# A change to a kernel

A Trainium2 kernel in raw Bass. Each change is traced through the code before it is run; then its result is given, and at the end why.

## The inputs

From the reference program:

~~~python
D_MODEL = 1024
BATCH = 1
SEQ = 512
DEPTH = 2
EPS = 1e-6
RWKV_HEADS = 8
RWKV_HEAD_DIM = 64
RWKV_DIM = RWKV_HEADS * RWKV_HEAD_DIM
DECAY_LORA = 64
AAA_LORA = 64
GATE_LORA = 160
RWKV_IN = 3 * RWKV_DIM + DECAY_LORA + AAA_LORA + GATE_LORA
GN_EPS = 64e-5
MLA_HEADS = 4
MLA_NOPE = 64
MLA_ROPE = 32
MLA_QK = MLA_NOPE + MLA_ROPE
MLA_V = 64
MLA_DIM = MLA_HEADS * MLA_V
Q_LORA = 192
KV_LORA = 128
MLA_IN = Q_LORA + KV_LORA + MLA_ROPE
ROPE_THETA = 10000.0
Q_BLOCK = 128
GMLP_GROUPS = 4
GMLP_GROUP_DIM = 64
GMLP_DIM = GMLP_GROUPS * GMLP_GROUP_DIM
CHUNK = 128
GMLP_IN = 2 * GMLP_DIM
N_IN = RWKV_IN + MLA_IN + GMLP_IN
D_MIX = RWKV_DIM + MLA_DIM + GMLP_DIM
MEM_TOKENS = 256
MEM_HEADS = 4
MEM_HEAD_DIM = 64
MEM_DIM = MEM_HEADS * MEM_HEAD_DIM
N_GROUPS = 4
EXPERTS_PER_GROUP = 8
N_EXPERTS = N_GROUPS * EXPERTS_PER_GROUP
TOP_K = 2
D_EXPERT = 512
MOE_BLOCK = 128
kernel_name = 'hybrid_rwkv7_mla_gmlp_memxattn_hmoe'
~~~

The reference program's inputs, by name, type and shape:

~~~text
x: float32 [1, 512, 1024]
mem: float32 [1, 256, 1024]
positions: int32 [1, 512]
norm_mix_g: float32 [2, 1024]
w_in: float32 [2, 1024, 2688]
shift_mu: float32 [2, 1824]
rwkv_w0: float32 [2, 512]
rwkv_w_up: float32 [2, 64, 512]
rwkv_a0: float32 [2, 512]
rwkv_a_up: float32 [2, 64, 512]
rwkv_g_up: float32 [2, 160, 512]
rwkv_k_k: float32 [2, 512]
rwkv_k_a: float32 [2, 512]
rwkv_r_k: float32 [2, 8, 64]
rwkv_ln_g: float32 [2, 512]
rwkv_ln_b: float32 [2, 512]
mla_q_norm_g: float32 [2, 192]
mla_w_uq: float32 [2, 192, 384]
mla_kv_norm_g: float32 [2, 128]
mla_w_ukv: float32 [2, 128, 512]
mla_q_g: float32 [2, 96]
mla_k_g: float32 [2, 96]
gmlp_v_norm_g: float32 [2, 256]
gmlp_ws: float32 [2, 4, 128, 128]
gmlp_b: float32 [2, 4, 128]
w_out: float32 [2, 1024, 1024]
mem_norm_g: float32 [1024]
mem_w_kv: float32 [1024, 512]
mem_k_g: float32 [64]
norm_mem_g: float32 [2, 1024]
mem_w_q: float32 [2, 1024, 256]
mem_q_g: float32 [2, 64]
mem_w_o: float32 [2, 256, 1024]
norm_ffn_g: float32 [2, 1024]
moe_w_group: float32 [2, 1024, 4]
moe_b_group: float32 [2, 4]
moe_w_expert: float32 [2, 1024, 32]
moe_b_expert: float32 [2, 32]
moe_w1: float32 [2, 32, 1024, 512]
moe_w3: float32 [2, 32, 1024, 512]
moe_w2: float32 [2, 32, 512, 1024]
~~~

## The kernel

This version passes the check below. Parts that the changes do not touch are left out, as marked.

~~~python
import numpy as np
import concourse.bass as bass
from concourse import mybir
from contextlib import ExitStack
F32 = mybir.dt.float32
I32 = mybir.dt.int32
BF16 = mybir.dt.bfloat16
ALU = mybir.AluOpType
ACT = mybir.ActivationFunctionType
AX = mybir.AxisListType.X
P = 128
DEPTH, SEQ, D = 2, 512, 1024
NT = SEQ // P
KD = D // P
MEM = 256
RC = 4
RH, RN = 8, 64
C, NC = 64, 8
HEADS = 4
QK, NOPE, HALF = 96, 64, 16
# ... lines 21 to 23 left out
CAP = 64
# ... lines 25 to 47 left out
        self.sem, self.n = sem, 0
# ... lines 49 to 54 left out
def build(nc, xT_d, memT_d, pos_d, inv_d, colp_d, memcol_d, w_in_d, lora_d, gup_d, gup2_d, wuq_d, wukv_d, wsT_d,
          gb_d, w_out_d, wkv_d, wm_d, wr_d, br_d, we_d, out_d):
    ctx = ExitStack()
    with ctx:
# ... lines 59 to 73 left out
        def sem(name):
            stage.append(held[0].enter_context(nc.semaphore(name)))
            return stage[-1]
# ... lines 77 to 115 left out
        banks = ctx.enter_context(nc.psum_tensor("bank", [P, 8, 512], F32))
        B = [banks[:, i, :] for i in range(8)]
        xT = sb("xT", [P, KD, SEQ])
        hT = sb("hT", [P, KD, SEQ])
        ring = sb("ring", [P, 6, 4096])
        arena = sb("arena", [P, 10880])
        ident = sb("ident", [P, P])
# ... lines 123 to 127 left out
        before = sb("before", [P, P])
        mask4 = sb("mask4", [P, 4, P])
        mask3 = mask4[:, 0:2, :].rearrange("p a t -> p (a t)")[:, 0:3 * C].rearrange("p (m t) -> p m t", m=3)
        causal = sb("causal", [P, P])
# ... lines 132 to 138 left out
        epsc = sb("epsc", [P, 8])
# ... lines 140 to 158 left out
        ahead = sb("ahead", [P, 3072])
# ... lines 160 to 175 left out
        def ring_view(unit, first, n):
            return ring[:, unit, first:first + n]
# ... lines 178 to 181 left out
        def keep_busy(bank, n, w):
            for _ in range(n):
                nc.tensor.matmul(bank[:, 0:w], ident[:, :], mask4[:, 0:w // P, :], start=True, stop=True)
# ... lines 185 to 234 left out
        def root_by_tile(eng, out, src):
            for i in range(NT):
                rows = slice(32 * i, 32 * i + 32)
# ... lines 238 to 267 left out
        def token_root(eng, i, bank, means):
            eng.wait_ge(means, i + 1)
            eng.activation(rsx[:, i * P:(i + 1) * P], bank[:, 0:P], ACT.Sqrt,
                           bias=epsc[:, 0:1]).then_inc(s_rt, 1)
# ... lines 272 to 350 left out
        with nc.Block() as block:
# ... lines 352 to 477 left out
            def _(eng):
# ... lines 479 to 494 left out
                eng.activation(m_tok, B[1][:, 0:2], ACT.Sqrt, bias=epsc[:, 0:1]).then_inc(s_mrt, 1)
# ... lines 496 to 505 left out
                for i in range(2):
                    eng.wait_ge(s_mkv, 3 + i)
                    eng.activation(memV[:, i, :], B[2 + i][:, 0:MEM], ACT.Copy,
                                   scale=m_tok[:, i:i + 1]).then_inc(s_mev, 1)
# ... lines 510 to 543 left out
        s_vc, s_ac, s_gp = [ctx.enter_context(nc.semaphore(x)) for x in ("dve_order_l", "act_order_l", "pool_order_l")]
        vch, ach, gch = Chain(s_vc), Chain(s_ac), Chain(s_gp)
        for layer in range(DEPTH):
# ... lines 547 to 600 left out
            with nc.Block() as block:
# ... lines 602 to 660 left out
                def _(eng):
                    a = ach.on(eng)
                    def evict(n):
# ... lines 664 to 666 left out
                        if shifted:
# ... lines 668 to 670 left out
                            eng.activation(shp[:, m % 2, 1:SEQ + 1], B[n % 4][:, :], ACT.Copy).then_inc(s_pad, 1)
                        else:
                            eng.activation(dest[j][0:w, :], B[n % 4][0:w, :], ACT.Copy).then_inc(s_pad, 1)
# ... lines 674 to 685 left out
                    if not layer:
                        for c in range(2):
                            eng.activation(krs[:, c, :], B[6 + c][:, 0:MEM], ACT.Sqrt,
                                           bias=epsc[:, 0:1]).then_inc(s_kr, 1)
                        eng.wait_ge(s_x0, 1)
                        for i in range(NT):
                            eng.activation(rsx[:, i * P:(i + 1) * P], B[3][:, i * P:(i + 1) * P], ACT.Sqrt,
                                           bias=epsc[:, 0:1]).then_inc(s_rt, 1)
# ... lines 694 to 702 left out
                    for z in range(2):
                        for n in range(2):
                            c = 2 * z + n
                            eng.wait_ge(s_ap, c + 1)
                            eng.activation(X4[:, c, :], B[4 + 2 * n][:, :], ACT.Tanh, scale=0.5,
                                           bias=half0[:, 4 + c:5 + c]).then_inc(s_ta, 1)
                            eng.wait_ge(s_wp, c + 1)
                            eng.activation(X3[:, c, :], B[5 + 2 * n][:, :], ACT.Tanh, scale=0.5,
                                           bias=half0[:, c:c + 1]).then_inc(s_th, 1)
# ... lines 712 to 726 left out
                    eng.activation(flat(X6), flat(X6), ACT.Exp).then_inc(s_ex, 1)
                    eng.activation(flat(X2), flat(X5), ACT.Exp, scale=-1.0).then_inc(s_ex, 1)
                    evict(12)
                    eng.activation(flat(X3), flat(X5), ACT.Exp).then_inc(s_ex, 1)
                    eng.activation(fexp, fexp, ACT.Exp).then_inc(s_ex, 1)
                    evict(13)
                    eng.wait_ge(s_ex, 4)
                    for z in range(2):
                        eng.wait_ge(s_ea, z + 1)
                        for e in range(2):
                            eng.activation(a_half.rearrange("p (z m e) j -> p z e m j", z=2, e=2)[:, z, e],
                                           B[4 + 2 * z + e][:, :].rearrange("p (m j) -> p m j", j=64),
                                           ACT.Copy).then_inc(s_eac, 1)
# ... lines 740 to 749 left out
                    for i in range(NT):
                        eng.wait_ge(s_pj, NTILE + i + 1)
                        eng.activation(gv[:, i, :], B[(NTILE + i) % 4][:, 0:256], ACT.Copy)
                        eng.activation(kr[:, i, :], B[(NTILE + i) % 4][:, 256:288], ACT.Copy).then_inc(s_pad, 1)
                @block.vector
                def _(eng):
# ... lines 756 to 774 left out
                    eng.tensor_tensor(shp[:, 0, 1:SEQ + 1], B[0][:, :], rsx, ALU.mult).then_inc(s_pad, 1)
# ... lines 776 to 805 left out
                    eng.reciprocal(hf, hf).then_inc(s_b3, 1)
# ... lines 807 to 864 left out
                def _(eng):
# ... lines 866 to 891 left out
                    def early_a():
                        eng.wait_ge(s_ab, 2)
                        for z in range(2):
                            for m in range(RH):
                                q, cc = 4 * z + m // 2, m % 2
                                tok = slice(q * C, (q + 1) * C)
                                for e in range(2):
                                    rows = slice(64 * e, 64 * e + 64)
# ... lines 900 to 994 left out
            def recurrent_pe(eng):
                def products(q, b):
                    tok = tokens_of(q)
                    for cc in range(2):
                        for m, (lt, rt) in enumerate(((kT, AT), (BT, rT), (kT, rT))):
                            o = (3 * cc + m) * C
                            for e in range(2):
                                rows = slice(64 * e, 64 * e + 64)
# ... lines 1003 to 1038 left out
                def w_state(q):
                    eng.wait_ge(s_stc, q)
                    for cc in range(2):
                        for e in range(2):
                            rows = slice(64 * e, 64 * e + 64)
# ... lines 1044 to 1065 left out
                def out_state(q):
                    for cc in range(2):
                        for g in range(2):
                            for e in range(2):
                                rows, o = slice(64 * e, 64 * e + 64), P * cc + C * (q % 2)
# ... lines 1071 to 1073 left out
                def out_local(q, m, Z):
                    for cc in range(2):
                        for g, R in enumerate(HALVES):
                            for e in range(2):
                                rows, o, h = slice(64 * e, 64 * e + 64), P * cc + C * (q % 2), 2 * cc + e
# ... lines 1079 to 1082 left out
                def latent_means(b):
                    for i in range(NT):
                        t, rows = slice(i * P, (i + 1) * P), slice(32 * i, 32 * i + 32)
# ... lines 1086 to 1119 left out
                def fill_first(q):
# ... lines 1121 to 1126 left out
                    elif q == 3:
                        eng.wait_ge(s_gm, 16)
                        nc.tensor.transpose(B[6][:, 0:P], lat_rows, ident[:, :]).then_inc(s_lp, 1)
# ... lines 1130 to 1192 left out
            def recurrent_pool(eng):
                for pair in range(NC // 2):
                    eng.wait_ge(s_g4, 2 * pair + 2)
                    for x in (BT, kT):
                        t = x[:, :, 2 * pair:2 * pair + 2, :, :].rearrange("p c q g t -> p c (q g) t")
                        eng.tensor_tensor(t, t, fexp[:, :, 2 * pair:2 * pair + 2, :].rearrange("p c q g -> p c (q g)")
                                          .unsqueeze(3).to_broadcast([P, 2, 4, C]), ALU.mult).then_inc(s_sk, 1)
            def recurrent_act(eng):
                def flipped(name, pair, b):
                    dst = {"v": Vt, "b": Bt, "k": Kt}[name]
                    eng.wait_ge(s_tr, FLIPS[name, pair])
                    eng.activation(dst[:, 2 * pair:2 * pair + 2, :].rearrange("p q n -> p (q n)"), B[b][:, :],
                                   ACT.Copy).then_inc(s_tc, 1)
                def diagonal(z):
                    eng.wait_ge(s_x0, z + 1)
                    eng.activation(XU[:, 16 * z:16 * z + 16, 0:32], XUc[:, 16 * z:16 * z + 16, 0:32],
                                   ACT.Copy).then_inc(s_xe, 1)
                def ak_v_kept(pair, b):
# ... lines 1211 to 1213 left out
                    eng.activation(Wm[:, 2 * (pair % 2):2 * (pair % 2) + 2, :].rearrange("p q n -> p (q n)"),
                                   B[b][:, :], ACT.Copy).then_inc(s_wbc, 1)
                def u_kept(q):
                    eng.wait_ge(s_u, q + 1)
                    eng.activation(Um, B[0][:, 0:256], ACT.Copy).then_inc(s_uc, 1)
                def out_kept(pair):
                    eng.wait_ge(s_o, 2 * pair + 2)
                    eng.activation(rT[:, :, P * pair:P * pair + P].rearrange("p (g c) t -> p g c t", g=2),
                                   banks[:, 3:5, 0:256].rearrange("p g (c t) -> p g c t", c=2),
                                   ACT.Copy).then_inc(s_yc, 1)
# ... lines 1224 to 1238 left out
                eng.activation(gsq, gv.rearrange("p i (g n) -> p (i g) n", n=RN), ACT.Square).then_inc(s_la, 1)
# ... lines 1240 to 1254 left out
                eng.activation(lat, lat, ACT.Sqrt, bias=epsc[:, 0:1]).then_inc(s_la, 1)
                eng.wait_ge(s_lv, GMLP_SUMS)
                eng.activation(g_rs, g_rs, ACT.Sqrt, scale=1.0 / RN, bias=epsc[:, 0:1]).then_inc(s_la, 1)
# ... lines 1258 to 1264 left out
            def recurrent_dve(eng):
                v = vch.on(eng)
                def turned(z):
                    eng.wait_ge(s_li[z], 32)
                    for half in range(2):
                        m = slice(16 * z + 8 * half, 16 * z + 8 * half + 8)
# ... lines 1271 to 1273 left out
                def masked(q, b):
                    eng.wait_ge(s_g4, q + 1)
                    for e in range(2):
                        eng.tensor_tensor(big[:, q].rearrange("p (c e) m t -> p e c (m t)", e=2)[:, e],
                                          B[b + e][:, 0:6 * C].rearrange("p (c x) -> p c x", c=2),
                                          mask3.rearrange("p m t -> p (m t)").unsqueeze(1).to_broadcast(
                                              [P, 2, 3 * C]), ALU.mult).then_inc(s_gm, 1)
                def level_masked(z, b):
                    eng.wait_ge(s_t1, z + 1)
                    eng.tensor_tensor(T1c[:, 16 * z:16 * z + 16, :], B[b][:, :].rearrange("p (m t) -> p m t", t=32),
                                      lvl[:, :].unsqueeze(1).to_broadcast([P, 16, 32]), ALU.mult).then_inc(s_tm, 1)
                def level_added(z, b):
                    eng.wait_ge(s_u1, z + 1)
                    m = slice(16 * z, 16 * z + 16)
# ... lines 1288 to 1295 left out
                def state_faded(q):
                    f = fexp[:, :, q, :].rearrange("p c g -> p g c").unsqueeze(3).to_broadcast([P, 2, 2, RN])
# ... lines 1298 to 1339 left out
                eng.tensor_reduce(g_rs, gsq, AX, ALU.add).then_inc(s_lv, 1)
# ... lines 1341 to 1356 left out
                eng.reciprocal(lat, lat).then_inc(s_lv, 1)
                v(eng.reciprocal(g_rs, g_rs))
# ... lines 1359 to 1362 left out
                f = gv.rearrange("p i (g n) -> p (i g) n", n=RN)
                eng.tensor_tensor(f, f, g_rs.unsqueeze(2).to_broadcast([P, 16, RN]), ALU.mult).then_inc(s_lv, 1)
# ... lines 1365 to 1367 left out
                eng.tensor_tensor(k1, rope_k[0], rope_k[1], ALU.subtract)
                v(eng.tensor_tensor(k2, rope_k[2], rope_k[3], ALU.add))
                v(eng.tensor_tensor(kr_sq, kr[:, :, :], kr[:, :, :], ALU.mult))
                v(eng.tensor_reduce(kr_sum, kr_sq, AX, ALU.add))
# ... lines 1372 to 1388 stand in the diff
                      for z in range(4)]
            wsm = arena[:, 4864:5376].rearrange("p (g t) -> p g t", g=4)
            gbb = arena[:, 5888:6144].rearrange("p (c t) -> p c t", c=2)
# ... lines 1392 to 1401 stand in the diff
            wmo = ring_view(5, 2048, 2048).rearrange("p (k n) -> p k n", k=2)
            SC = float(QK) ** -0.5
            b_q = (B[5], B[6], B[7], B[0])
            b_k = (B[1], B[2], B[5], B[6])
# ... lines 1406 to 1449 stand in the diff
                eng.dma_start(wsm, wsT_d[lay].rearrange("a p g n -> p (a g) n")).then_inc(s_gw, 16)
                for half in range(2):
                    for c in range(2):
                        eng.dma_start(gbb[64 * half:64 * half + 64, c, :],
                                      gb_d[lay, 2 * c + half, :].broadcast_to([64, P])).then_inc(s_gb, 16)
                eng.wait_ge(s_gn7, RC)
                eng.dma_start(ring[:, 5, :], wm_d[lay].rearrange("a p n -> p (a n)")).then_inc(s_wm, 16)
                eng.wait_ge(s_go, RC)
                for z in range(2):
# ... lines 1459 to 1464 stand in the diff
                eng.tensor_tensor(wsm, wsm, mask4[:, 2:3, :].to_broadcast([P, 4, P]),
                                  ALU.mult).then_inc(s_ws, 1)
                eng.wait_ge(s_gb, 64)
                eng.wait_ge(s_ws, 1)
                for c in range(2):
                    eng.wait_ge(s_gm2, c + 1)
                    eng.tensor_tensor(hT[:, 6 + c, :], hT[:, 6 + c, :], uT[:, c, :], ALU.mult).then_inc(s_gmo, 1)
            def attention_pe(eng):
                def up_q(i):
                    t = slice(i * P, (i + 1) * P)
# ... lines 1475 to 1480 left out
                def gate(c):
                    nc.tensor.matmul(b_gate[c][:, :], gup_w[:, c * P:(c + 1) * P], gd, start=True, stop=False)
                    nc.tensor.matmul(b_gate[c][:, :], gup2_w[:, c * P:(c + 1) * P], sg2, start=False,
                                     stop=True).then_inc(s_gg, 1)
                def spread(c):
                    heads_given(b_spread[c], c, gn_rs).then_inc(s_gn7, 1)
                def flip_qk(src, h, bank):
                    for i in range(NT):
                        last = nc.tensor.transpose(bank[0:QK, i * P:(i + 1) * P], src[:, i, h, :], ident[:, :])
# ... lines 1490 to 1493 left out
                for c in range(RC):
# ... lines 1495 to 1497 left out
                eng.wait_ge(s_gn3, RC)
                heads_summed(B[4], gn_sq).then_inc(s_gn4, 1)
                up_q(2)
                eng.wait_ge(s_gn2, RC)
                gate(0)
                eng.wait_ge(s_gn5, 1)
                spread(0)
# ... lines 1505 to 1513 left out
                spread(1)
                eng.wait_ge(s_gx, 1)
                gate(1)
                eng.wait_ge(s_qn, 1)
                for h in range(HEADS):
                    if h < 3:
                        eng.wait_ge(s_upc, 4 + h)
                    else:
                        eng.wait_ge(s_go, 1)
                    flip_qk(q_sb, h, b_flip[h])
                eng.wait_ge(s_upc, 8)
                spread(2)
                gate(2)
                def mix(c):
                    eng.wait_ge((s_gx, s_go)[c], 2)
# ... lines 1529 to 1535 left out
                eng.wait_ge(s_ws, 1)
                eng.wait_ge(s_lv, GMLP_NORMED)
                mix(0)
                eng.wait_ge(s_qn, 2)
                for h in range(HEADS):
# ... lines 1541 to 1570 stand in the diff
                    eng.activation(gn_sq[:, c, :], B[c][:, :], ACT.Square).then_inc(s_gn3, 1)
                def keep(c):
                    eng.activation(rT[:, c, :], B[c][:, :], ACT.Copy).then_inc(s_gn2, 1)
                def q_out(i):
                    eng.wait_ge(s_up, i + 1)
                    eng.wait_ge(s_lv, FACTORS)
                    eng.activation(q_sb[:, i, :, :], b_q[i][:, 0:384].rearrange("p (h n) -> p h n", h=HEADS),
                                   ACT.Copy, scale=lat[:, 2 * i:2 * i + 1]).then_inc(s_upc, 1)
                def k_out(i):
                    eng.wait_ge(s_up, NT + i + 1)
# ... lines 1581 to 1587 stand in the diff
                    dst = (qT if z < 4 else kTm)[0:QK, z % 4, :]
                    eng.activation(dst, bank[0:QK, :], ACT.Copy,
                                   scale=col("q_g" if z < 4 else "k_g")[0:QK, :]).then_inc(s_qc, 1)
                eng.activation(small[:, 628:629], epsc[:, 0:1], ACT.Sqrt)
                square(0)
                keep(0)
                square(1)
                keep(1)
                square(2)
                square(3)
# ... lines 1598 to 1604 stand in the diff
                    q_out(i)
                eng.wait_ge(s_upc, 4)
                eng.activation(qk_sq, q_sb.rearrange("p i h n -> p (i h) n"), ACT.Square).then_inc(s_r1, 1)
                k_out(0)
# ... lines 1609 to 1615 stand in the diff
                eng.activation(k_sq, k_sb.rearrange("p i h n -> p (i h) n")[:, :, 0:NOPE],
                               ACT.Square).then_inc(s_r1, 1)
                for z in range(HEADS):
# ... lines 1619 to 1644 stand in the diff
                sin_b = sinT[:, :, :].unsqueeze(2).to_broadcast([P, NT, HEADS, HALF])
                def gn_scale(c):
                    eng.wait_ge(s_gn7, c + 1)
                    v(eng.scalar_tensor_tensor(out=gn_x[:, c, :], in0=rT[:, c, :], scalar=col("ln_g", c),
                                               in1=b_spread[c][:, :], op0=ALU.mult, op1=ALU.mult))
                    eng.sem_inc(s_gx, 1)
                def gn_shift(c):
                    v(eng.scalar_tensor_tensor(out=gn_x[:, c, :], in0=gn_x[:, c, :], scalar=col("ln_b", c),
                                               in1=bonus[:, c, :], op0=ALU.add, op1=ALU.add))
                def gn_gate(c):
                    eng.wait_ge(s_gg, c + 1)
                    eng.tensor_tensor(hT[:, c, :], gn_x[:, c, :], b_gate[c][:, :], ALU.mult).then_inc(s_go, 1)
                def gn_out(c):
                    gn_scale(c)
                    gn_shift(c)
                    gn_gate(c)
                def mix_out(c):
                    eng.wait_ge(s_sp, c + 1)
                    eng.wait_ge(s_gb, 64)
                    eng.scalar_tensor_tensor(out=hT[:, 6 + c, :].rearrange("p (n t) -> p n t", t=P),
                                             in0=b_mix[c][:, :].rearrange("p (n t) -> p n t", t=P),
                                             scalar=col("gv_g", c),
                                             in1=gbb[:, c:c + 1, :].to_broadcast([P, NT, P]),
                                             op0=ALU.mult, op1=ALU.add).then_inc(s_gm2, 1)
                eng.wait_ge(s_o, NC)
                eng.tensor_copy(k_sb[:, :, :, NOPE:QK], kr[:, :, :].unsqueeze(2).to_broadcast(
                    [P, NT, HEADS, 2 * HALF]))
                eng.wait_ge(s_gn4, 1)
                v(eng.tensor_scalar(gn_var, B[4][:, 0:P], 1.0 / RN, GN_EPS, ALU.mult, ALU.add))
                eng.reciprocal(gn_var, gn_var).then_inc(s_gn6, 1)
                eng.wait_ge(s_gn2, RC)
                gn_out(0)
                eng.wait_ge(s_upc, 4)
                q1, q2 = q_sb[:, :, :, NOPE:NOPE + HALF], q_sb[:, :, :, NOPE + HALF:QK]
                for t, x, y in ((0, q1, cos_b), (1, q2, sin_b), (2, q2, cos_b), (3, q1, sin_b)):
                    last = eng.tensor_tensor(rope_t[t], x, y, ALU.mult)
                v(last)
                eng.wait_ge(s_r1, 1)
                v(eng.tensor_reduce(qk_rs[:, 0:16], qk_sq, AX, ALU.add))
# ... lines 1684 to 1701 stand in the diff
                                  ALU.mult).then_inc(s_qn, 1)
# ... lines 1703 to 1725 stand in the diff
                    attention_sp(eng)
                @block.gpsimd
                def _(eng):
                    recurrent_pool(eng)
# ... lines 1730 to 1752 left out
            xf = small[:, 32:48].rearrange("p (i h) -> p i h", h=HEADS)
            x_var = B[7][:, 0:16].rearrange("p (i h) -> p i h", h=HEADS)
# ... lines 1755 to 1760 left out
            SCX = float(RN) ** -0.5
# ... lines 1762 to 1770 left out
            ahead_w = [ahead[:, 1024 + DE * z:1024 + DE * z + DE] for z in range(4)]
# ... lines 1772 to 1784 left out
            def query_sums(eng, c):
# ... lines 1786 to 1790 left out
                for i in range(NT):
                    o = B[7][:, 4 * i + 2 * c:4 * i + 2 * c + 2]
                    nc.tensor.matmul(o, nrm_acc[:, i * P:(i + 1) * P], epsc[:, 3:5], start=i == 0, stop=False)
# ... lines 1794 to 1797 left out
            def scores_x(eng, c):
# ... lines 1799 to 1801 left out
                for i in range(NT):
                    for e in range(2):
                        rows = slice(64 * e, 64 * e + 64)
                        last = nc.tensor.matmul(B[2 * e + i // 2][:, (i % 2) * MEM:(i % 2 + 1) * MEM],
                                                qx[rows, c, i * P:(i + 1) * P], memKT[rows, c, :], start=True, stop=True)
                last.then_inc(s_xs, 1)
            def flip_x(eng, h):
# ... lines 1809 to 1813 left out
                for m in range(2):
                    for i in range(NT):
                        last = nc.tensor.transpose(B[4 + m][:, i * P:(i + 1) * P],
                                                   Px[h % 2][:, i, m * P:(m + 1) * P], ident[:, :])
# ... lines 1818 to 1828 left out
            def exp_x(eng, h, i0, i1):
# ... lines 1830 to 1833 left out
                for i in range(i0, i1):
                    n = 4 * h + i
                    eng.activation(Px[h % 2][:, i, :], B[2 * (h % 2) + i // 2][:, (i % 2) * MEM:(i % 2 + 1) * MEM],
                                   ACT.Exp, scale=xf[:, i, h:h + 1], bias=mxx[:, n:n + 1],
                                   accum_out=smx[:, n:n + 1]).then_inc(s_xe, 1)
            def copy_x(eng, h):
                for m in range(2):
# ... lines 1841 to 1843 left out
                    eng.activation(PXT[h % 2][:, m, :], B[4 + m][:, :], ACT.Copy).then_inc(s_xg, 1)
            def out_x(eng, c):
                eng.wait_ge(s_xv, c + 1)
                eng.activation(oX[:, c, :], B[6 + c][:, :], ACT.Copy).then_inc(s_xo, 1)
            def max_x(eng, v, h):
                eng.wait_ge(s_xs, h // 2 + 1)
                for z in range(2):
                    last = eng.tensor_reduce(mxx[:, 4 * h + 2 * z:4 * h + 2 * z + 2],
                                             B[2 * (h % 2) + z][:, :].rearrange("p (i m) -> p i m", i=2), AX, ALU.max)
# ... lines 1853 to 1858 left out
            def query_root(eng, c):
                eng.wait_ge(s_q2, c + 1)
                eng.activation(xf[:, :, 2 * c:2 * c + 2], x_var[:, :, 2 * c:2 * c + 2], ACT.Sqrt,
                               bias=epsc[:, 5:6]).then_inc(s_q3, 1)
            def query_factors(eng, c):
                f = xf[:, :, 2 * c:2 * c + 2]
                eng.wait_ge(s_q3, c + 1)
                eng.reciprocal(f, f).then_inc(s_q5, 1)
# ... lines 1867 to 1895 left out
            xg0, spread = hT[:, 0, :], hT[:, 1, :]
# ... lines 1897 to 2021 left out
            with nc.Block() as block:
                @block.sync
                def _(eng):
# ... lines 2025 to 2031 left out
                    eng.dma_start(ahead[:, 1024:3072], third_up[:, 0:4 * DE]).then_inc(s_x1, 16)
# ... lines 2033 to 2079 left out
                def _(eng):
                    eng.wait_ge(s_wm, 16)
                    eng.tensor_tensor(wmq, wmq, colp[:, COLS["g_mem"]:COLS["g_mem"] + KD].unsqueeze(2)
                                      .to_broadcast([P, KD, 2 * P]), ALU.mult).then_inc(s_wq, 1)
                    eng.tensor_tensor(wr[:, :, :], wr[:, :, :], colp[:, COLS["g_ffn"]:COLS["g_ffn"] + KD].unsqueeze(2)
                                      .to_broadcast([P, KD, NG + NE]), ALU.mult).then_inc(s_wq, 1)
# ... lines 2086 to 2278 left out
                def _(eng):
# ... lines 2280 to 2300 left out
                    eng.activation(lgT, B[6][0:36, :], ACT.Copy).then_inc(s_ltc, 1)
                    norm_root(eng)
                    eng.wait_ge(s_rr, NT + 1)
                    for z in range(2 * NT):
                        eng.wait_ge(s_ht, z + 1)
                        eng.activation(h_whole[z // 2][:, 512 * (z % 2):512 * (z % 2) + 512], b_turn[z % 4][:, :],
                                       ACT.Copy, scale=rs4[:, z // 2:z // 2 + 1]).then_inc(s_htc, 1)
                    def first_parts(z0, z1):
                        for z in range(z0, z1):
                            cols = slice(512 * (z % 2), 512 * (z % 2) + 512)
                            eng.activation(parts[0][:, z // 2, cols], h_whole[z // 2][:, cols],
                                           ACT.Copy).then_inc(s_h1, 1)
# ... lines 2313 to 2315 left out
                    eng.activation(eg, eg, ACT.Exp).then_inc(s_ge2, 1)
                    eng.wait_ge(s_ed, 1)
                    eng.activation(ratio, ratio, ACT.Exp).then_inc(s_ee, 1)
                    first_parts(2, 2 * NT)
                    def up_out(g, u):
                        w = u % 2
                        eng.wait_ge(s_mu, GE * g + (u + 1))
                        eng.activation(hr[w], b_up[w][:, :], ACT.Copy).then_inc(s_hr, 1)
                    for z in range(2 * NT):
# ... lines 2325 to 2327 left out
                        eng.activation(parts[1][:, z // 2, 512 * (z % 2):512 * (z % 2) + 512], rest[z % 2],
                                       ACT.Copy).then_inc(s_h2, 1)
# ... lines 2330 to 2530 left out
            with nc.If(n_more > (1 if FINAL else 0)):
                clear(o_sem.values())
                nc.all_engine_barrier()
                with nc.Fori(1 if FINAL else 0, n_more) as j:
                    e = nc.values_load(smalli[0:1, bass.ds(16 + j, 1)], min_val=0, max_val=NE - 1)
                    b = nc.values_load(smalli[0:1, bass.ds(32 + j, 1)], min_val=1, max_val=SEQ // CAP - 1)
                    with nc.Block() as block:
# ... lines 2538 to 2543 left out
                        def _(eng):
# ... lines 2545 to 2559 left out
                            for k in range(KD):
                                rows = slice(CAP * (k // 4), CAP * (k // 4) + CAP)
# ... lines 2562 to 2565 left out
                        def _(eng):
                            eng.wait_ge(o_sem["g"], 1)
                            eng.activation(xr0, B[0][:, :], ACT.Copy).then_inc(o_sem["xr"], 1)
                            eng.wait_ge(o_sem["up"], 1)
                            eng.activation(hr[0], B[3][:, :], ACT.Copy).then_inc(o_sem["hr"], 1)
# ... lines 2571 to 2573 left out
                            eng.activation(spread, B[1][:, :], ACT.Copy).then_inc(o_sem["spc"], 1)
                        @block.vector
                        def _(eng):
                            eng.tensor_tensor(
# ... lines 2578 to 2580 left out
                                .to_broadcast([P, NT, CAP]), ALU.is_equal).then_inc(o_sem["sel"], 1)
# ... lines 2582 to 2635 left out
def pack(inputs):
# ... lines 2637 to 2662 left out
    def rows(a):
# ... lines 2664 to 2699 left out
~~~

## The check

Each version is built for the chip and then run in the instruction-level simulator with its race detector on. The run must end, and the outputs must be finite and agree with the reference within bounds. A version can fail by a data race, a semaphore race, a deadlock, NaN or inf, wrong values, a read of memory that it has not written, or a refusal by the build. The simulator fills memory that was never written with NaN and refuses most reads of bytes that still belong to an earlier tile.

## Change 1, to the kernel above

~~~diff
--- before.py
+++ after.py
@@ -1372,17 +1372,18 @@
             s_gn1, s_gn2, s_gn3, s_gn4 = sem("gn_centred"), sem("gn_kept"), sem("gn_squared"), sem("gn_var")
             s_gn5, s_gn6, s_gg = sem("gn_root"), sem("gn_factors"), sem("gate_done")
             s_gn7, s_gx, s_go = sem("gn_factors_spread"), sem("gn_scaled"), sem("gn_out")
-            s_gz = sem("gn_factors_zeroed")
+            s_gz = sem("v_ones_and_gn_factors_zeroed")
             s_gw, s_gb, s_ws = sem("gmlp_w_loaded"), sem("gmlp_b_loaded"), sem("gmlp_weights")
             gn_sq, gn_x = [fours(ring_view(4, 0, 2048)) for _ in range(2)]
             gn_var, gn_rs = ring_view(4, 2048, P), ring_view(4, 2560, 512)
             q_sb = ring_view(0, 0, 1536).rearrange("p (i h n) -> p i h n", i=NT, h=HEADS)
             k_sb = ring_view(0, 1536, 1536).rearrange("p (i h n) -> p i h n", i=NT, h=HEADS)
-            v_sb = ring_view(0, 3072, 1024).rearrange("p (i n) -> p i n", i=NT)
+            v_sb = ahead[:, 512:512 + NT * HEADS * (RN + 1)].rearrange("p (i h n) -> p i h n", i=NT, h=HEADS)
+            o_sb = ring_view(0, 3072, 1024).rearrange("p (i n) -> p i n", i=NT)
             qT = ring_view(1, 0, 2048).rearrange("p (h t) -> p h t", h=HEADS)
             kTm = ring_view(1, 2048, 2048).rearrange("p (h t) -> p h t", h=HEADS)
             PT = [ring_view(2, 2048 * z, 2048).rearrange("p (j q) -> p j q", j=NT) for z in range(2)]
-            Pm = [arena[:, 512 * z:512 * z + 512] for z in range(2)]
+            Pm = [arena[:, 512 * z:512 * z + 512] for z in range(3)]
             qk_sq = arena[:, 2048:3584].rearrange("p (i n) -> p i n", n=QK)
             k_sq = arena[:, 2048:3072].rearrange("p (i n) -> p i n", n=NOPE)
             rope_t = [arena[:, 3584 + 256 * z:3840 + 256 * z].rearrange("p (i h n) -> p i h n", i=NT, h=HEADS)
@@ -1392,10 +1393,11 @@
             qk_rs = small[:, 16:48]
             mx, sm = small[:, 576:592], small[:, 592:608]
             s_up, s_upc = sem("mla_up"), sem("mla_up_copied")
-            s_r1, s_r2, s_r3 = sem("qk_squares"), sem("qk_sums"), sem("qk_root")
+            s_r1, s_r2 = sem("qk_squares_and_roots"), sem("qk_sums")
             s_qn, s_qt, s_qc = sem("qk_normed"), sem("qk_transposed"), sem("qk_copied")
-            s_sc, s_mx, s_ex2, s_pn = sem("scores"), sem("score_max"), sem("probs"), sem("probs_normed")
-            s_pt, s_pc, s_pv, s_oc = sem("probs_transposed"), sem("probs_copied"), sem("pv_done"), sem("mla_out")
+            s_sc, s_mx, s_ex2, s_on = sem("scores"), sem("score_max"), sem("probs"), sem("last_probs_copied_and_heads_normed")
+            s_pt, s_pc = sem("probs_transposed"), sem("probs_copied")
+            s_pv, s_of, s_oc = sem("pv_done"), sem("heads_flipped"), sem("mla_out")
             s_sp, s_gm2, s_gmo = sem("gmlp_mixed"), sem("gmlp_biased"), sem("gmlp_out")
             w_out = ring[:, 3:5, :].rearrange("p u (k n) -> p (u k) n", k=4)
             wmq = ring_view(5, 0, 2048).rearrange("p (k n) -> p k n", k=KD)
@@ -1406,44 +1408,83 @@
             b_spread, b_gate = (B[4], B[7], B[5], B[0]), (B[3], B[4], B[6], B[1])
             b_flip = B[0:4]
             b_mix = (B[7], B[4])
-            b_sc, b_turned, b_pv = (B[2], B[3]), (B[5], B[6]), (B[4], B[7])
+            b_sc, b_turned, b_pv, b_out = (B[2], B[3], B[5]), (B[7], B[6]), (B[4], B[1]), B[0]
+            TURNS = NT * HEADS
+            LAST = NT - 1
             def copy_probs(eng, n):
                 h, i = n // NT, n % NT
                 eng.wait_ge(s_pt, n + 1)
-                if i == 0 and h >= 2:
-                    eng.wait_ge(s_pv, h - 1)
-                eng.activation(PT[h % 2][:, 0:i + 1, i * P:(i + 1) * P],
-                               b_turned[n % 2][:, 0:(i + 1) * P].rearrange("p (j q) -> p j q", q=P),
-                               ACT.Copy).then_inc(s_pc, 1)
-            def mla_out(eng, h):
-                rows = slice(64 * (h % 2), 64 * (h % 2) + 64)
-                eng.wait_ge(s_pv, h + 1)
-                eng.activation(hT[rows, 4 + h // 2, :], b_pv[h % 2][rows, :], ACT.Copy).then_inc(s_oc, 1)
-            def norm_probs(eng, v, n):
-                w = (n % NT + 1) * P
+                if h >= 2:
+                    eng.wait_ge(s_pv, n - 2 * NT + 1)
+                out = PT[h % 2][:, 0:i + 1, i * P:(i + 1) * P]
+                src = b_turned[n % 2][:, 0:(i + 1) * P].rearrange("p (j q) -> p j q", q=P)
+                if i == LAST:
+                    eng.tensor_copy(out, src).then_inc(s_on, 1)
+                else:
+                    eng.activation(out, src, ACT.Copy).then_inc(s_pc, 1)
+            def probs_copied(eng, n):
+                if n % NT == LAST:
+                    eng.wait_ge(s_on, 2 * (n // NT) + 1)
+                else:
+                    eng.wait_ge(s_pc, LAST * (n // NT) + n % NT + 1)
+            def norm_head(eng, v, h):
+                eng.wait_ge(s_pv, NT * (h + 1))
+                src = b_pv[h % 2][:, 0:NT * (RN + 1)].rearrange("p (i n) -> p i n", i=NT)
+                f = sm[:, NT * h:NT * h + NT]
+                v(eng.reciprocal(f, src[:, :, RN]))
+                eng.tensor_tensor(o_sb[:, :, RN * h:RN * h + RN], src[:, :, 0:RN],
+                                  f.unsqueeze(2).to_broadcast([P, NT, RN]), ALU.mult).then_inc(s_on, 1)
+            def score(eng, n):
+                h, i = n // NT, n % NT
+                w = (i + 1) * P
+                if n >= 3:
+                    eng.wait_ge(s_ex2, n - 2)
+                else:
+                    eng.wait_ge(s_qc, 2 * HEADS)
+                if n == 2:
+                    eng.wait_ge(s_gx, 3)
+                nc.tensor.matmul(b_sc[n % 3][:, 0:w], qT[0:QK, h, i * P:w], kTm[0:QK, h, 0:w], start=True,
+                                 stop=False)
+                nc.tensor.matmul(b_sc[n % 3][:, w - P:w], ident[:, :], causal[:, :], start=False,
+                                 stop=True).then_inc(s_sc, 1)
+            def flip_probs(eng, n):
                 eng.wait_ge(s_ex2, n + 1)
-                v(eng.reciprocal(sm[:, n:n + 1], sm[:, n:n + 1]))
-                eng.tensor_scalar(Pm[n % 2][:, 0:w], Pm[n % 2][:, 0:w], sm[:, n:n + 1], None,
-                                  ALU.mult).then_inc(s_pn, 1)
-            def flip_probs(eng, n):
-                eng.wait_ge(s_pn, n + 1)
                 if n >= 2:
-                    eng.wait_ge(s_pc, n - 1)
+                    probs_copied(eng, n - 2)
+                else:
+                    eng.wait_ge(s_gm2, 1)
+                    eng.wait_ge(s_go, 3)
                 for j in range(n % NT + 1):
                     last = nc.tensor.transpose(b_turned[n % 2][:, j * P:(j + 1) * P],
-                                               Pm[n % 2][:, j * P:(j + 1) * P], ident[:, :])
+                                               Pm[n % 3][:, j * P:(j + 1) * P], ident[:, :])
                 last.then_inc(s_pt, 1)
-            def pv(eng, h):
-                rows = slice(64 * (h % 2), 64 * (h % 2) + 64)
-                eng.wait_ge(s_pc, NT * (h + 1))
-                if h >= 2:
-                    eng.wait_ge(s_oc, h - 1)
-                elif h == 0:
+            def pv(eng, n):
+                h, i = n // NT, n % NT
+                probs_copied(eng, n)
+                if n == 0:
                     eng.wait_ge(s_gm2, 2)
-                for j in range(NT):
-                    last = nc.tensor.matmul(b_pv[h % 2][rows, j * P:SEQ], v_sb[:, j, h * 64:(h + 1) * 64],
-                                            PT[h % 2][:, j, j * P:SEQ], start=j == 0, stop=j == NT - 1)
+                    eng.wait_ge(s_gz, 1)
+                if n == NT:
+                    eng.wait_ge(s_go, RC)
+                if i == 0 and h >= 2:
+                    eng.wait_ge(s_on, 2 * (h - 1))
+                for j in range(i + 1):
+                    last = nc.tensor.matmul(b_pv[h % 2][:, i * (RN + 1):(i + 1) * (RN + 1)],
+                                            PT[h % 2][:, j, i * P:(i + 1) * P], v_sb[:, j, h, :], start=j == 0,
+                                            stop=j == i)
                 last.then_inc(s_pv, 1)
+            def flip_heads(eng, c):
+                eng.wait_ge(s_on, 4 * c + 4)
+                if c:
+                    eng.wait_ge(s_oc, c)
+                else:
+                    eng.wait_ge(s_gx, RC)
+                for i in range(NT):
+                    last = nc.tensor.transpose(b_out[:, i * P:(i + 1) * P], o_sb[:, i, c * P:(c + 1) * P], ident[:, :])
+                last.then_inc(s_of, 1)
+            def mla_out(eng, c):
+                eng.wait_ge(s_of, c + 1)
+                eng.activation(hT[:, 4 + c, :], b_out[:, :], ACT.Copy).then_inc(s_oc, 1)
             def attention_sp(eng):
                 clear(late)
                 eng.wait_ge(s_tr, FLIPS["k", 3])
@@ -1459,6 +1500,7 @@
                     eng.dma_start(ring[:, 3 + z, :], w_out_d[lay, :, 4096 * z:4096 * z + 4096].rearrange("a p n -> p (a n)")
                                   ).then_inc(s_wo[z], 16)
             def attention_pool(eng):
+                eng.memset(v_sb[:, :, :, RN:RN + 1], 1.0).then_inc(s_gz, 1)
                 eng.wait_ge(s_o, NC)
                 eng.memset(gn_rs, 0.0).then_inc(s_gz, 1)
                 eng.wait_ge(s_gw, 16)
@@ -1541,30 +1583,21 @@
                     eng.wait_ge(s_qc, h + 1)
                     flip_qk(k_sb, h, b_flip[h])
                 mix(1)
-                n = 0
-                for h in range(HEADS):
-                    for i in range(NT):
-                        w = (i + 1) * P
-                        if n >= 2:
-                            eng.wait_ge(s_ex2, n - 1)
-                        else:
-                            eng.wait_ge(s_qc, 2 * HEADS)
-                        nc.tensor.matmul(b_sc[n % 2][:, 0:w], qT[0:QK, h, i * P:w], kTm[0:QK, h, 0:w], start=True,
-                                         stop=False)
-                        nc.tensor.matmul(b_sc[n % 2][:, w - P:w], ident[:, :], causal[:, :], start=False,
-                                         stop=True).then_inc(s_sc, 1)
-                        if n >= 2:
-                            flip_probs(eng, n - 2)
-                        if n == 2:
-                            spread(3)
-                        if n == 3:
-                            gate(3)
-                        n += 1
-                    if h >= 1:
-                        pv(eng, h - 1)
-                flip_probs(eng, n - 2)
-                flip_probs(eng, n - 1)
-                pv(eng, HEADS - 1)
+                for n in range(TURNS + 4):
+                    if n < TURNS:
+                        score(eng, n)
+                    if n >= 4:
+                        pv(eng, n - 4)
+                    if 2 <= n < TURNS + 2:
+                        flip_probs(eng, n - 2)
+                    if n == 2:
+                        spread(3)
+                    if n == 3:
+                        gate(3)
+                    if n == 13:
+                        flip_heads(eng, 0)
+                keep_busy(B[2], 4, P)
+                flip_heads(eng, 1)
             def attention_act(eng):
                 def square(c):
                     eng.wait_ge(s_gn1, c + 1)
@@ -1581,7 +1614,7 @@
                     src = b_k[i][:, :].rearrange("p (h n) -> p h n", h=HEADS)
                     eng.activation(k_sb[:, i, :, 0:NOPE], src[:, :, 0:NOPE], ACT.Copy,
                                    scale=lat[:, 2 * i + 1:2 * i + 2])
-                    eng.activation(v_sb[:, i, :].rearrange("p (h n) -> p h n", h=HEADS), src[:, :, NOPE:P],
+                    eng.activation(v_sb[:, i, :, 0:RN], src[:, :, NOPE:P],
                                    ACT.Copy, scale=lat[:, 2 * i + 1:2 * i + 2]).then_inc(s_upc, 1)
                 def flipped_out(z, bank):
                     eng.wait_ge(s_qt, z + 1)
@@ -1598,7 +1631,7 @@
                 keep(2)
                 keep(3)
                 q_out(0)
-                eng.wait_ge(s_gz, 1)
+                eng.wait_ge(s_gz, 2)
                 eng.wait_ge(s_gn6, 1)
                 root_by_tile(eng, gn_rs, gn_var).then_inc(s_gn5, 1)
                 for i in range(1, NT):
@@ -1609,7 +1642,7 @@
                 k_out(1)
                 eng.wait_ge(s_r2, 1)
                 eng.activation(qk_rs[:, 0:16], qk_rs[:, 0:16], ACT.Sqrt, scale=1.0 / QK,
-                               bias=epsc[:, 0:1]).then_inc(s_r3, 1)
+                               bias=epsc[:, 0:1]).then_inc(s_r1, 1)
                 k_out(2)
                 k_out(3)
                 eng.wait_ge(s_upc, 8)
@@ -1619,26 +1652,23 @@
                     flipped_out(z, b_flip[z])
                 eng.wait_ge(s_r2, 2)
                 eng.activation(qk_rs[:, 16:32], qk_rs[:, 16:32], ACT.Sqrt, scale=1.0 / QK,
-                               bias=epsc[:, 0:1]).then_inc(s_r3, 1)
+                               bias=epsc[:, 0:1]).then_inc(s_r1, 1)
                 eng.activation(small[:, 628:629], epsc[:, 2:3], ACT.Exp)
                 for z in range(HEADS, 2 * HEADS):
                     flipped_out(z, b_flip[z - HEADS])
-                n = 0
-                for h in range(HEADS):
-                    for i in range(NT):
-                        w = (i + 1) * P
+                for n in range(TURNS + 2):
+                    if n < TURNS:
+                        w = (n % NT + 1) * P
                         eng.wait_ge(s_mx, n + 1)
-                        if n >= 2:
-                            eng.wait_ge(s_pt, n - 1)
-                        eng.activation(Pm[n % 2][:, 0:w], b_sc[n % 2][:, 0:w], ACT.Exp, scale=SC,
-                                       bias=mx[:, n:n + 1], accum_out=sm[:, n:n + 1]).then_inc(s_ex2, 1)
-                        if n >= 1:
-                            copy_probs(eng, n - 1)
-                        n += 1
-                    if h >= 1:
-                        mla_out(eng, h - 1)
-                copy_probs(eng, n - 1)
-                mla_out(eng, HEADS - 1)
+                        if n >= 3:
+                            eng.wait_ge(s_pt, n - 2)
+                        eng.activation(Pm[n % 3][:, 0:w], b_sc[n % 3][:, 0:w], ACT.Exp, scale=SC,
+                                       bias=mx[:, n:n + 1]).then_inc(s_ex2, 1)
+                    if n >= 2 and (n - 2) % NT != LAST:
+                        copy_probs(eng, n - 2)
+                    if n == 14:
+                        mla_out(eng, 0)
+                mla_out(eng, 1)
             def attention_dve(eng):
                 v = vch.on(eng)
                 cos_b = cosT[:, :, :].unsqueeze(2).to_broadcast([P, NT, HEADS, HALF])
@@ -1684,18 +1714,18 @@
                 eng.sem_inc(s_r2, 1)
                 eng.tensor_tensor(q1, rope_t[0], rope_t[1], ALU.subtract)
                 v(eng.tensor_tensor(q2, rope_t[2], rope_t[3], ALU.add))
-                eng.wait_ge(s_r3, 1)
+                eng.wait_ge(s_r1, 2)
                 v(eng.reciprocal(qk_rs[:, 0:16], qk_rs[:, 0:16]))
                 f = q_sb.rearrange("p i h n -> p (i h) n")
                 eng.tensor_tensor(f, f, qk_rs[:, 0:16].unsqueeze(2).to_broadcast([P, 16, QK]),
                                   ALU.mult).then_inc(s_qn, 1)
                 gn_out(1)
-                eng.wait_ge(s_r1, 2)
+                eng.wait_ge(s_r1, 3)
                 v(eng.tensor_reduce(qk_rs[:, 16:32], k_sq, AX, ALU.add))
                 k_rs = qk_rs[:, 16:32].rearrange("p (i h) -> p i h", i=NT)
                 v(eng.tensor_tensor(k_rs, k_rs, kr_sum.unsqueeze(2).to_broadcast([P, NT, HEADS]), ALU.add))
                 eng.sem_inc(s_r2, 1)
-                eng.wait_ge(s_r3, 2)
+                eng.wait_ge(s_r1, 4)
                 v(eng.reciprocal(qk_rs[:, 16:32], qk_rs[:, 16:32]))
                 f = k_sb.rearrange("p i h n -> p (i h) n")
                 eng.tensor_tensor(f, f, qk_rs[:, 16:32].unsqueeze(2).to_broadcast([P, 16, QK]),
@@ -1703,23 +1733,22 @@
                 gn_out(2)
                 mix_out(0)
                 mix_out(1)
-                n = 0
-                for h in range(HEADS):
-                    for i in range(NT):
-                        w = (i + 1) * P
+                for n in range(TURNS + 2):
+                    if n < TURNS:
                         eng.wait_ge(s_sc, n + 1)
-                        v(eng.tensor_reduce(mx[:, n:n + 1], b_sc[n % 2][:, 0:w], AX, ALU.max))
+                        v(eng.tensor_reduce(mx[:, n:n + 1], b_sc[n % 3][:, 0:(n % NT + 1) * P], AX, ALU.max))
                         eng.tensor_scalar(mx[:, n:n + 1], mx[:, n:n + 1], -SC, None, ALU.mult).then_inc(s_mx, 1)
-                        if n >= 1:
-                            norm_probs(eng, v, n - 1)
-                        if n == 4:
-                            gn_scale(3)
-                        if n == 5:
-                            gn_shift(3)
-                        if n == 8:
-                            gn_gate(3)
-                        n += 1
-                norm_probs(eng, v, n - 1)
+                    if n >= 2 and (n - 2) % NT == LAST:
+                        copy_probs(eng, n - 2)
+                    if n >= 8 and n % NT == 0:
+                        norm_head(eng, v, n // NT - 2)
+                    if n == 3:
+                        gn_scale(3)
+                    if n == 4:
+                        gn_shift(3)
+                    if n == 5:
+                        gn_gate(3)
+                norm_head(eng, v, HEADS - 1)
             with nc.Block() as block:
                 @block.sync
                 def _(eng):
~~~

### Trace

1. Hunks in order.
 - Names: `v_sb` moves to `ahead[:, 512:1552]` as [P,4,4,65]; `o_sb` takes ring unit 0, columns 3072:4096; `Pm` gains a third buffer, `arena[:, 1024:1536]`; `s_gz` serves two memsets.
 - Semaphores: `s_r3` folds into `s_r1`; `s_pn` goes; `s_on` and `s_of` arrive.
 - Banks: `b_sc` 2,3,5; `b_turned` 7,6; `b_pv` 4,1; `b_out` 0.
 - Helpers: `copy_probs` is split between ScalarE and VectorE; `norm_head`, `score`, `pv` per turn and `flip_heads` are new.
 - Pool: a memset of ones precedes the `s_o` wait.
 - PE, ACT and DVE loops: pipelined over 16 turns, with PV four turns behind. `k_out` writes columns 0:64 of each `v_sb` head.
 - The square and root waits use `s_r1` 1 to 4.

2. Does the new PV arithmetic agree with the old? `PT[h % 2][:, j, i*P:(i+1)*P]` is [key, query], so as the stationary operand its transpose is taken. The moving operand `v_sb[:, j, h, :]` is [key, 65], giving [query, 65] with the probability sum in column 64. Causal work stops at `j == i`. `norm_head` takes `src[:, :, RN]`, [P,4], and multiplies columns 0:64 by its reciprocal. `flip_heads(c)` transposes `o_sb[:, i, c*P:(c+1)*P]`, which is heads 2c and 2c+1, into rows 0:64 and 64:128 of `hT[:, 4 + c, :]`. That is the old placement, so the values agree.

3. Is the PSUM accumulation sound? Each head's bank holds four 65-column groups, 260 fp32 of 512. Group i is finished before group i+1 begins with `start=j == 0`. The Trainium skill (PSUM) says a first matmul clears a bank's bits but leaves its data, and an open group in that bank would be damaged. Only one is open at a time, because `pv(n)` issues its whole loop at once and the other head uses another bank. Finished groups keep their data.

4. `s_on` counts. DVE copies turn 3 at n=5 (value 1), norms head 0 at n=8 (2), copies turn 7 at n=9 (3), norms head 1 at n=12 (4), copies turn 11 at n=13 (5), norms head 2 at n=16 (6), copies turn 15 at n=17 (7), and norms head 3 last (8). `probs_copied` asks `2*h+1`: 1, 3, 5, 7. `pv` asks 2 for head 2 and 4 for head 3. `flip_heads` asks 4 and 8. Every target matches one in-order producer. ACT copies three per head, so `LAST*h + i + 1` gives 1,2,3,4,5,6 and so on, also right.

5. Buffer reuse. `Pm[n % 3]`: exp n waits `s_pt >= n-2`, which is flip n-3, the last reader. `b_sc[n % 3]`: score n waits `s_ex2 >= n-2`, exp n-3; the maximum was read before it through `s_mx`. `b_turned[n % 2]`: flip n waits for the copy of n-2, whichever engine made it. `PT`: turn 8 waits `s_pv >= 1` and turn 11 waits `s_pv >= 4`; only PV turns 0 and 3 respectively read those query columns. `b_pv` reuse by head 2 waits for norm 0. `o_sb` head 2 lands in columns 128:192 while flip 0 reads 0:128.

6. First use of each bank after the earlier stage. All eight `s_qc` clear banks 0 to 3 of the flips before score 0.
 - B[5]: read by `gn_scale(2)`; score 2 waits `s_gx >= 3`.
 - B[7]: read by `mix_out(0)`; flip 0 waits `s_gm2 >= 1`.
 - B[6]: read by `gn_gate(2)`; `s_go >= 3` is awaited before flips 0 and 1.
 - B[4]: read by `mix_out(1)`; `pv(0)` waits `s_gm2 >= 2`.
 - B[1]: holds `gate(3)`; `pv(4)` waits `s_go >= RC`.
 - B[0]: holds `spread(3)`; `flip_heads(0)` waits `s_gx >= RC`, and the second flip waits `s_oc >= 1`.
 - `keep_busy(B[2], 4, P)` follows score 15 in B[2]; flip 15 has already waited `s_ex2 >= 16`, after the final exp read that bank.

7. Could the queues block each other?
 - PE n=3 issues score 3, flip 1, then `gate(3)`; DVE n=3 needs `spread(3)`, issued at PE n=2, and DVE n=5 needs `gate(3)`.
 - PE n=5 issues score 5, PV 1 (copied by ACT at n=3) and flip 3; DVE n=5 then takes max 5 and copies turn 3.
 - PE n=7 PV 3 waits `s_on` 1 from that copy; DVE n=8 norm 0 waits `s_pv` 4 from it.
 - PE n=8 score 8 precedes PV 4, whose `s_go` 4 came at DVE n=5.
 - PE n=12 PV 8 wants norm 0, DVE n=8. PE n=13 `flip_heads(0)` wants norm 1, DVE n=12, whose PV 7 was issued at PE n=11.
 - ACT n=14: exp 14 needs score 14, issued after `flip_heads(0)`; that flip needs nothing from ACT n=14. `mla_out(0)` follows.
 - Tail: flip 15 at PE n=17, copy 15 at DVE n=17, PV 15 at PE n=19, norm 3, flip 1, `mla_out(1)`.
 No wait points forward in a circle.

8. `s_gz`: both increments come from Pool in order. `pv(0)` needs the ones (1); the ACT root needs the zeros (2). `k_out` writes columns 0:64 and the memset writes column 64, so they do not overlap; PE has passed `s_upc >= 8` before PV. `s_r1` is raised only by ACT: q squares 1, q root 2, k squares 3, k root 4, and the DVE waits match.

9. Legality. DVE reads one PSUM input in `tensor_copy`, `reciprocal` and the multiply; the other multiply input is SBUF. Pool touches only SBUF. Chained `v(eng.reciprocal(...))` guards `f` before use. `sm` is no longer written by ACT, and each `f` is written before it is read.

10. Who else owns the moved bytes? `ahead_w` covers columns 1024:3072, and its printed load `ahead[:, 1024:3072]` stands in the next block, after attention. Any use of columns 512:1024 during recurrence or attention is left out. So is any earlier owner of arena 1024:1536, although exp 2 writes there. Nothing printed shows a collision. `o_sb` sits in the old `v_sb` columns, which attention already held to its end; the printed `w_out` load targets units 3 and 4 only, after `s_go >= RC`.

11. What does `clear(late)` include? Its list is left out; the early `s_gz` increment follows Pool's recurrent waits on `s_g4`. The printed lines do not make it a race.

12. Weighing: no fault follows from the printed lines. The riskiest access is the ones memset into `ahead` before `s_o`; its use by PV is closed by `eng.wait_ge(s_gz, 1)`, while earlier owners of those columns remain unseen. The forecast is a pass, with residual risk of a race over `ahead` or arena 1024:1536.

Verdict before the run: it passes the check (chance of passing: 80 in 100).

### Result

The version passed the check.

## Why change 1 passed

A near version failed with a data race:

~~~text
PsumBankConflict: PSUM bank conflict (core 0): PE WRITE(bank) and the earlier DVE READ(bank) both use PSUM bank 5, partitions 0-31, and nothing orders them: the earlier instruction is DVE instruction #266 and engine PE is only synchronized with DVE instructions through #265.
[cut]
~~~

From that version to this one:

~~~diff
--- before.py
+++ after.py
@@ -1442,4 +1442,6 @@
                 else:
                     eng.wait_ge(s_qc, 2 * HEADS)
+                if n == 2:
+                    eng.wait_ge(s_gx, 3)
                 nc.tensor.matmul(b_sc[n % 3][:, 0:w], qT[0:QK, h, i * P:w], kTm[0:QK, h, 0:w], start=True,
                                  stop=False)
@@ -1452,4 +1454,5 @@
                 else:
                     eng.wait_ge(s_gm2, 1)
+                    eng.wait_ge(s_go, 3)
                 for j in range(n % NT + 1):
                     last = nc.tensor.transpose(b_turned[n % 2][:, j * P:(j + 1) * P],
~~~

The riskiest access is score 2. The change adds `B[5]` as `b_sc[2]`, while `B[5]` is also `b_spread[2]`, which `gn_scale(2)` reads on DVE. Score 2 takes the `else` branch, `eng.wait_ge(s_qc, 2 * HEADS)`. That reaches back through the k flips to the DVE k normalisation (`s_qn` 2), which stands just before `gn_out(2)`. Nothing in it covers `gn_scale(2)`.

`if n == 2:` / `eng.wait_ge(s_gx, 3)` closes the gap: the third `s_gx` increment follows `gn_scale(2)`, chained by `v(...)`. Scores 0 and 1 use `B[2]` and `B[3]`. From n=3 a score waits on `s_ex2`, whose exp follows a DVE maximum issued after `gn_out(2)`.

The near version lacks that wait. It also lacks `eng.wait_ge(s_go, 3)` before flips 0 and 1, which concerns `B[6]`, read by `gn_gate(2)`; the printed message does not name that bank. Its message names bank 5, a PE write and DVE read #266, with PE synchronised through #265. Likely #265 is the k normalisation and #266 `gn_scale(2)`. The deciding rule is in the message and in the Trainium skill (PSUM): two engines on one bank and quadrant need ordering.

In the kernel before the change `B[5]` was `b_turned[0]`; its first flip waited `s_pn`, raised by DVE after `gn_out(2)`.

On a chip. No chip run of this version is shown, and a pass in the simulator leaves that open.

The trace in hindsight. The forecast was right. Step 6 decided it: "score 2 waits `s_gx >= 3`" is one of the two waits that the near version lacks, and its bank is the one in its message. The recount of `s_on` (1 to 8, awaited at 1, 3, 5, 7, at 2 and 4, and at 4 and 8), of `s_pv` and of the tail turns agrees with the code. Step 12 names the `ahead` memset as the riskiest access, not score 2, which step 6 had closed. Steps 10 and 11 rested on left-out lines (earlier owners of `ahead` 512:1024 and arena 1024:1536, and the list `late`); the pass settles those doubts for the simulator.

To carry over. When a rotation of score buffers gains a PSUM bank, take the first turn that writes it and check that its wait covers the bank's last reader on another engine, not just an earlier instruction on that engine.
